# A change to a kernel

A Trainium2 kernel in Tile for eight cores. Each change is traced through the code before it is run; then its result is given, and at the end why.

## The inputs

From the reference program:

~~~python
D_MODEL = 1024
BATCH = 1
SEQ = 1024
DEPTH = 2
CTX_LEN = 256
GRID_W = 64
BLOCK = 128
WINDOW = 128
RET_HEADS = 4
RET_DK = 128
RET_DV = 128
RET_W = RET_HEADS * RET_DV
HEAD_DIM = 64
WIN_Q_HEADS = 8
WIN_KV_HEADS = 2
AX_Q_HEADS = 8
AX_KV_HEADS = 2
WIN_W = WIN_Q_HEADS * HEAD_DIM
AX_W = AX_Q_HEADS * HEAD_DIM
ROPE_BASE = 10000.0
EPS = 1e-6
NEG = -1e30
IN_SIZES = (RET_HEADS * RET_DK, RET_HEADS * RET_DK, RET_W, RET_W,
            WIN_W, WIN_KV_HEADS * HEAD_DIM, WIN_KV_HEADS * HEAD_DIM, WIN_W,
            AX_W, AX_KV_HEADS * HEAD_DIM, AX_KV_HEADS * HEAD_DIM, AX_W,
            3 * D_MODEL)
IN_W = sum(IN_SIZES)
kernel_name = 'hybrid_retention_window_axial_dit_block'
_drawn_inputs = setup_float32
def setup_float32(seed: int = 0) -> dict:
    key = jax.random.key(0)
    ks = jax.random.split(key, 20)
    f32 = jnp.float32
    nrm = lambda k, shp: jax.random.normal(k, shp, f32)
    base_decay = 1.0 - 2.0 ** (-5.0 - jnp.arange(RET_HEADS, dtype=f32))
    base_logit = jnp.log(base_decay / (1.0 - base_decay))
    return {
        'x': nrm(ks[0], (BATCH, SEQ, D_MODEL)),
        'c': nrm(ks[1], (BATCH, D_MODEL)),
        'ctx': nrm(ks[2], (BATCH, CTX_LEN, D_MODEL)),
        'c_ctx': nrm(ks[3], (D_MODEL,)),
        'norm_w': 1.0 + 0.02 * nrm(ks[4], (DEPTH, D_MODEL)),
        'w_mod': nrm(ks[5], (DEPTH, D_MODEL, 3 * D_MODEL)) * (0.5 * D_MODEL ** -0.5),
        'b_mod': 0.01 * nrm(ks[6], (DEPTH, 3 * D_MODEL)),
        'w_in': nrm(ks[7], (DEPTH, D_MODEL, IN_W)) * D_MODEL ** -0.5,
        'ret_decay_fwd': base_logit[None] + 0.05 * nrm(ks[8], (DEPTH, RET_HEADS)),
        'ret_decay_bwd': base_logit[None] + 0.05 * nrm(ks[9], (DEPTH, RET_HEADS)),
        'win_sink': 0.5 * nrm(ks[10], (DEPTH, WIN_Q_HEADS)),
        'ax_q_gain': 1.0 + 0.02 * nrm(ks[11], (DEPTH, HEAD_DIM)),
        'ax_k_gain': 1.0 + 0.02 * nrm(ks[12], (DEPTH, HEAD_DIM)),
        'w_proj_ret': nrm(ks[13], (DEPTH, RET_W, D_MODEL)) * RET_W ** -0.5,
        'w_proj_win': nrm(ks[14], (DEPTH, WIN_W, D_MODEL)) * WIN_W ** -0.5,
        'w_proj_ax': nrm(ks[15], (DEPTH, AX_W, D_MODEL)) * AX_W ** -0.5,
        'w_out': nrm(ks[16], (DEPTH, D_MODEL, D_MODEL)) * D_MODEL ** -0.5,
        'final_norm_w': 1.0 + 0.02 * nrm(ks[17], (D_MODEL,)),
    }
def setup_float32(seed=0):
    import zlib
    import numpy as np
    out = dict(_drawn_inputs(seed))
    spreads = {}
    factors = {'norm_w': 8.0,
     'b_mod': 6.82,
     'win_sink': 8.0,
     'ax_q_gain': 8.0,
     'ax_k_gain': 8.0,
     'final_norm_w': 2.876}
    for name, (base, spread) in spreads.items():
        noise = np.random.default_rng([zlib.crc32(name.encode()), seed]).standard_normal(out[name].shape)
        drawn = base * np.exp(spread * noise) if base else spread * noise
        out[name] = __import__('jax').numpy.asarray(drawn.astype(out[name].dtype))
    for name, factor in factors.items():
        out[name] = (out[name] * factor).astype(out[name].dtype)
    return out
def setup_inputs():
    return {k: jnp.asarray(v).astype(jnp.bfloat16) for k, v in setup_float32(0).items()}
~~~

## The kernel

This version passes the check below. Parts that the changes do not touch are left out, as marked.

~~~python
import numpy as np
import ml_dtypes
from concourse import bass, mybir
F32 = mybir.dt.float32
BF = mybir.dt.bfloat16
FH = mybir.dt.float16
AF = mybir.ActivationFunctionType
OP = mybir.AluOpType
AX = mybir.AxisListType
ALL8 = ("core_a", "core_b", "hbm")
EPS = 1e-6
GROUPS = [list(range(8))]
C_RQ, C_RK, C_RV, C_RG = 0, 512, 1024, 1536
C_WQ, C_WK, C_WG = 2048, 2560, 2816
C_AQ, C_AK, C_AG = 3328, 3840, 4096
C_MG = 4608
def input_shard_spec():
    return {
        "x": (None, ALL8, None),
        "ctx": (None, ALL8, None),
        "w_mod": (None, None, ALL8),
    }
# ... lines 23 to 81 left out
    def words(a, dt):
        return np.ascontiguousarray(a.astype(dt)).view(f32)
# ... lines 84 to 89 left out
def kernel(tc, ins, outs):
# ... lines 91 to 100 left out
    with ExitStack() as es:
# ... lines 102 to 104 left out
        pp = es.enter_context(tc.psum_pool(name="pp", bufs=4))
        ps = es.enter_context(tc.psum_pool(name="ps", bufs=2))
        cur = [None]
        def stage(name):
            if cur[0] is not None:
                cur[0].__exit__(None, None, None)
            cur[0] = nc.named_scope(name) if name else None
            if name:
                cur[0].__enter__()
        def ct(shape, dt, name, tag=None):
            return cp.tile(shape, dt, name=name, tag=tag or name)
        def f32t(name):
            return wk.tile([128, 512], F32, name=name, tag="F", bufs=6)
        def fht(name, dt=FH):
            return wk.tile([128, 512], dt, name=name, tag="H", bufs=6)
        def wt(shape, dt, name, bufs=1, tag=None):
            return wk.tile(shape, dt, name=name, tag=tag or name, bufs=bufs)
        def ppt(dt=F32, name="ppt"):
            return pp.tile([128, 512 if dt == F32 else 1024], dt, name=name, tag="pp")
        def s2t(name="s2"):
            return ps.tile([128, 2, 512], F32, name=name, tag="s2")
        def tt(eng, out, a, b, op):
            return eng.tensor_tensor(out, a, b, op)
        stage("loads")
        xc_tok = wp.tile([128, 8, 512], BF, name="xc_tok", tag="w")
# ... lines 130 to 134 left out
        wmod = [wp.tile([128, 8, 512], BF, name="wmod0", tag="w"), None]
# ... lines 136 to 142 left out
        def wchunk(parts, name):
            w = wp.tile([128, 8, 512], BF, name=name, tag="w")
            off = 0
            for l, a, b in parts:
                nc.sync.dma_start(
                    out=w[:, :, off:off + b - a],
                    in_=ins["w_in"][l].rearrange("(k p) n -> p k n", p=128)[:, :, a:b],
                )
                off += b - a
            return w
# ... lines 153 to 198 left out
        th = ct([128, 16], F32, "th")
        act.activation(th[:], cT, AF.Tanh, scale=0.5)
        sil = ct([128, 16], F32, "sil")
        dve.scalar_tensor_tensor(sil[:], th[:], 1.0, cT, OP.add, OP.mult)
# ... lines 203 to 208 left out
        def load_vec():
            pk = ppt(BF)
            pe.transpose(pk[:, 0:68], pack[0:68, :], identb[0:68, 0:68])
            dve.tensor_copy(vec[:], pk[:, 0:68])
# ... lines 213 to 230 left out
        def do_mod_fin(l, rb):
            rv = rb[:].rearrange("p r (t c) -> p (r t) c", c=2)
            tt(dve, modg[l][:], rv, vec[:, l * 24:l * 24 + 24].unsqueeze(2).to_broadcast([128, 24, 2]), OP.add)
            A = ct([128, 8, 2], F32, f"modA{l}")
            dve.tensor_scalar(A[:], modg[l][:, 8:16, :], 1.0, None, OP.add)
            tt(dve, A[:], A[:], vec[:, 48 + 8 * l:56 + 8 * l].unsqueeze(2).to_broadcast([128, 8, 2]), OP.mult)
            gt = ct([128, 8, 2], F32, f"modG{l}")
            dve.tensor_scalar(gt[:], modg[l][:, 16:24, :], 0.25, None, OP.mult)
            return A, modg[l][:, 0:8, :], gt
# ... lines 240 to 243 left out
        for q4 in range(4):
            pt = ppt(BF)
            ptv = pt[:, 0:320].rearrange("p (k t) -> p k t", t=160)
            ks = slice(q4 * 2, q4 * 2 + 2)
            for k in range(2):
# ... lines 249 to 255 left out
        wmod[1] = wp.tile([128, 8, 512], BF, name="wmod1", tag="w")
# ... lines 257 to 266 left out
        def late_consts():
            dve.tensor_copy(mask4c[:].rearrange("p (h q) -> p h q", h=4), mask4[:, :, 0:32])
            tt(dve, sk32[:].rearrange("p l g h -> p l (g h)"), sinkbc[:].rearrange("p (l x) -> p l x", l=2), hot8.unsqueeze(1).to_broadcast([128, 2, 8]), OP.mult)
            dve.tensor_reduce(sc32[:], sk32[:], AX.X, OP.add)
            dve.tensor_copy(sinkcol[:], sc32[:])
            dve.tensor_reduce(sink8[:], sc32[:], AX.X, OP.add)
            dve.tensor_scalar(sink8[:], sink8[:], 8.0, None, OP.mult)
            dve.tensor_scalar(sinkbc8[:], sinkbc[:], 8.0, None, OP.mult)
        fd = deque()
        def decay_tables(l):
            if l == 0:
                late_consts()
                dve.tensor_copy(av[:], avec[:])
                act.activation(lg[:], av[:], AF.Abs)
                act.activation(lg[:], lg[:], AF.Exp, scale=-1.0)
                act.activation(lg[:], lg[:], AF.Ln, bias=one_t[:])
                dve.tensor_scalar(av[:], av[:], 0.0, None, OP.min)
                tt(dve, lg[:], av[:], lg[:], OP.subtract)
            L = ct([128, 8], F32, f"L{l}")
            dve.tensor_copy(L[:].rearrange("p (d h) -> p d h", d=2), lg[:].rearrange("p (d l h) -> p d l h", d=2, l=2)[:, :, l, :])
            kd = ct([128, 2, 2, 4], F32, f"kd{l}")
            for ty in range(2):
                for d in range(2):
                    act.activation(kd[:, ty, d, :], L[:, d * 4:d * 4 + 4], AF.Exp, scale=tcol[:, ty * 2 + d:ty * 2 + d + 1])
            gam = ct([128, 2, 8], F32, f"gam{l}")
            act.activation(gam[:, 0, :], L[:], AF.Exp, scale=128.0)
            act.activation(gam[:, 1, :], L[:], AF.Exp, scale=32.0)
            gs = ct([128, 2, 2, 4], F32, f"gs{l}")
            tt(dve, gs[:].rearrange("p a b c -> p (a b) c"), gam[:].rearrange("p a (d h) -> p (a d) h", d=2),
               hot.unsqueeze(1).to_broadcast([128, 4, 4]), OP.mult)
            gsel = ct([128, 4], F32, f"gsel{l}")
            dve.tensor_reduce(gsel[:], gs[:].rearrange("p a b c -> p (a b) c"), AX.X, OP.add)
            srow = None
            if l == 0:
# ... lines 301 to 304 left out
            D = ct([128, 2, 4, 128], FH, f"D{l}")
            qd = ct([128, 2, 4, 160], FH, f"qd{l}")
            for d in range(2):
                for h in range(4):
                    i = d * 4 + h
                    fd.append(lambda d=d, h=h, i=i: act.activation(qd[:, d, h, :], qrow[:, d, :], AF.Exp, scale=L[:, i:i + 1]))
            for d in range(2):
                for h in range(4):
                    i = d * 4 + h
                    fd.append(lambda d=d, h=h, i=i: act.activation(D[:, d, h, :], diff[:, d, :], AF.Exp, scale=L[:, i:i + 1]))
                fd.append(lambda d=d: tt(pool, D[:, d], D[:, d], keep[:, d].unsqueeze(1).to_broadcast([128, 4, 128]), OP.mult))
            return D, qd, kd, gsel, srow
        def regroup(t0, nt, dst, src):
            out = []
            for g in range(2):
                a, b = max(t0, 2 * g), min(t0 + nt, 2 * g + 2)
                if a >= b:
                    continue
                for odd in range(2):
                    h0 = 2 * (a - 2 * g) + odd
                    h1 = 2 * (b - 1 - 2 * g) + odd + 1
                    out.append((dst[g * 64:g * 64 + 64, h0:h1:2], src[odd * 64:odd * 64 + 64, a - t0:b - t0]))
            return out
        def scols(w, base, t):
            return w[:, :, base + t * 128:base + (t + 1) * 128]
        def proj(out, wap, hs, n0, n1):
            n = len(hs) * 8
            i = 0
            for k in range(8):
                for h in hs:
                    pe.matmul(out, lhsT=wap[:, k], rhs=h[:, k, n0:n1], start=(i == 0), stop=(i == n - 1))
                    i += 1
        def h_sq(xt, k0, nk, n, sq):
            act.activation(sq[:, k0:k0 + nk, 0:n], xt[:, k0:k0 + nk, 0:n], AF.Square)
        def h_rstd(sq, n):
            m = ppt()
            for k in range(8):
                pe.matmul(m[:, 0:n], lhsT=ones_b[:], rhs=sq[:, k, 0:n], start=(k == 0), stop=(k == 7))
            r = wt([128, 160], F32, "rst")
            act.activation(r[:, 0:n], m[:, 0:n], AF.Ln, scale=1.0 / 1024, bias=eps_t[:])
            act.activation(r[:, 0:n], r[:, 0:n], AF.Exp, scale=-0.5)
            return r
        def layer(l, xT, sqx, wts):
            first = l == 0
            Q = 160 if first else 128
            NC = 6 if first else 4
            NW = NC // 2
            A, Bv, Gt = mod[l]
            fa, fb = deque(), deque()
            def fill(q, n=1):
                for _ in range(n):
                    if q:
                        q.popleft()()
            def v3(ap, b):
                return ap.rearrange("p (a b) -> p a b", b=b)
# ... lines 360 to 366 left out
            for k0 in (0, 4):
                ks = slice(k0, k0 + 4)
                tt(dve, xr[:, ks], xT[:, ks], rst[:].unsqueeze(1).to_broadcast([128, 4, 160]), OP.mult)
                for k in range(k0, k0 + 4):
                    for cc, (t0, t1) in enumerate(((0, 128), (128, 160))):
# ... lines 372 to 377 left out
                        if first or k % 2:
                            act.activation(hh[:, k, t0:t1], xr[:, k, t0:t1], AF.Identity, scale=a_, bias=b_)
                        if first or k % 2 == 0:
                            dve.tensor_scalar((xr if first else hh)[:, k, t0:t1], xr[:, k, t0:t1], a_, b_, OP.mult, OP.add)
# ... lines 382 to 384 left out
            def head_sq(src, m):
                sq = (f32t("hr_sqf") if first else fht("hr_sq", BF))[:, 0:m]
                act.activation(sq, src, AF.Square)
                return sq
            def head_rms(src, sq, m, gain):
                mp = ppt()
                pe.matmul(mp[:, 0:m], lhsT=(blk32[:] if first else blk), rhs=sq, start=True, stop=True)
                r = f32t("hr_r")[:, 0:m]
                act.activation(r, mp[:, 0:m], AF.Ln, bias=eps_t[:])
                act.activation(r, r, AF.Exp, scale=-0.5)
                xn = f32t("hr_x")[:, 0:m]
                dve.scalar_tensor_tensor(xn, src, gain, r, OP.mult, OP.mult)
                return xn
            def rope1(src, m):
                xh = fht("r_xh")[:, 0:m]
                act.copy(xh, src)
                xl = None
                if first:
                    xl = fht("r_xl")[:, 0:m]
                    tt(dve, xl, src, xh, OP.subtract)
                return src, xh, xl
            def rope2(pre, nt, n, dst_hi, dst_lo, t0=None):
# ... lines 407 to 434 left out
                for d_, s_ in regroup(t0, nt, dst_hi, yh):
                    dve.tensor_copy(d_, s_)
            def ret_units(w, n, scale, name):
                o = wt([128, 4, 160], FH, name)
                def unit(t0):
                    p_ = ppt()
                    for t in range(2):
                        proj(p_[:, t * n:(t + 1) * n], scols(w, 0, t0 + t), [hh], 0, n)
                    act.activation(o[:, t0:t0 + 2, 0:n], v3(p_[:, 0:2 * n], n), AF.Copy, scale=scale)
                fa.append(lambda: unit(0))
                fa.append(lambda: unit(2))
                return o
# ... lines 447 to 449 left out
            GQ = 3 if first else 4
            def gate(w, name, swap):
                G = wt([128, 4, 160], FH, name)
                def unit(t0, nt):
# ... lines 454 to 458 left out
                    th = v3(fht("g_th")[:, 0:m], Q)
                    act.activation(th, pv, AF.Tanh, scale=0.5)
                    if not swap:
                        dve.scalar_tensor_tensor(G[:, t0:t0 + nt, 0:Q], th, 1.0, pv, OP.add, OP.mult)
# ... lines 463 to 472 left out
            def mg_unit(n0, nt):
                if not tm:
                    tm.append(wt([128, 24, 160], FH, "tm"))
                m = nt * Q
                p_ = ppt()
                for t in range(nt):
                    n = n0 + t
                    proj(p_[:, t * Q:(t + 1) * Q], scols(wts[f"mg{n // 4}"], 0, n % 4), [hh], 0, Q)
                act.activation(tm[0][:, n0:n0 + nt, 0:Q], v3(p_[:, 0:m], Q), AF.Tanh, scale=0.5)
            Gw = gate(wts["wg"], "Gw", True)
            Ga = gate(wts["ag"], "Ga", True)
# ... lines 484 to 521 left out
            def qP(nm, i):
                p_ = s2t()[:, 0, :] if nm == "w" else ppt()[:]
                for t in range(step):
                    proj(p_[:, t * Q:(t + 1) * Q], scols(wts[nm + "q"], 0, i * step + t), hs, 0, Q)
                return p_[:, 0:m]
            def qS2(nm, i, pre):
                hi, lo = qs[nm]
                rope2(pre, step, Q, hi[:, :, 0:Q], lo[:, :, 0:Q] if first else None, i * step)
            def ret_rope(x, n, name):
# ... lines 531 to 537 left out
                for d in range(2):
                    o = wt([128, 4, 160], FH, f"{name}{d}")
                    t2 = wt([128, 4, 160], FH, "rr_t2")
                    t1 = wt([128, 4, 160], FH, "rr_t1")
                    cs = ropeh[:, 2 * d, 0:n].unsqueeze(1).to_broadcast([128, 4, n])
                    sn = ropeh[:, 2 * d + 1, 0:n].unsqueeze(1).to_broadcast([128, 4, n])
                    tt(dve, t1[:, :, 0:n], x[:, :, 0:n], cs, OP.mult)
                    tt(dve, t2[:, :, 0:n], xs[:, :, 0:n], sn, OP.mult)
                    tt(dve, o[:, :, 0:n], t1[:, :, 0:n], t2[:, :, 0:n], OP.add)
                    res.append(o)
                return res
            def v_tok():
                vl = wt([128, 4, 128], FH, "vl")
                vc = wt([32, 4, 128], FH, "vc")
                tp = ppt(FH)
                for h in range(4):
                    pe.transpose(tp[:, h * 128:(h + 1) * 128], rvT[:, h, 0:128], identh)
                for h in range(4):
                    pe.transpose(tp[0:32, 512 + h * 128:640 + h * 128], rvT[:, h, 128:160], identh)
                act.copy(vl[:].rearrange("p a b -> p (a b)"), tp[:, 0:512])
                act.copy(vc[:].rearrange("p a b -> p (a b)"), tp[0:32, 512:1024])
                return vl, vc
# ... lines 560 to 652 left out
            pool.tensor_copy(kcx[:], eb[:, 1:9, :, 128:160].rearrange("p r c t -> p c r t"))
            kcv = kcx[:].rearrange("p c r t -> p c (r t)")
            full = slice(0, 128)
            def ctx_ap(comp, u, psl):
                return kcv[psl, comp, u * 128:(u + 1) * 128]
            def values(name, tiles):
                n = len(tiles)
                V = wt([128, n, 128], FH, "V" + name)
                for t0 in range(0, n, 8):
                    nt = min(8, n - t0)
                    tp = ppt(FH)
                    for t in range(nt):
                        pe.transpose(tp[:, t * 128:(t + 1) * 128], tiles[t0 + t], identh)
                    act.copy(V[:, t0:t0 + nt], v3(tp[:, 0:nt * 128], 128))
                return V
            def gs(g):
                return slice(g * 64, g * 64 + 64)
            class Br:
                pass
            def branch(win, q, G, name):
                b = Br()
                b.win, (b.qh, b.ql), b.G, b.name = win, q, G, name
                b.c0 = 0 if win else NW
                if win:
                    b.tiles = [nb[:, i, NW - 1, :] for i in range(3)] + [ctx_ap(NW - 1, u, full) for u in range(2)]
                else:
                    b.tiles = [eb[:, 1 + r, NC - 1, 0:128] for r in range(8)] + [ctx_ap(NC - 1, u, full) for u in range(2)]
                b.nk = len(b.tiles)
                b.nlat = b.nk - 2
                b.og = wt([128, 4, 160], FH, "og" + name, tag="rv" if win else "rq")
                return b
            def key(b, j, part, gsl):
                if j >= b.nlat:
                    return ctx_ap(b.c0 + part, j - b.nlat, gsl)
                if b.win:
                    return nb[gsl, j, part, :]
                return eb[gsl, 1 + j, b.c0 + part, 0:128]
            def max_steps(b):
                mx = wt([128, 2, 4, 3], F32, "mx" + b.name)
                b.mx = mx
                def q_(g, h):
                    return b.qh[gs(g), h, 0:128]
                def ctxk(g, u0, u1):
                    return kcv[gs(g), b.c0, u0 * 32:u1 * 32]
                def run(emit, outs, two):
                    if two:
                        s = s2t()
                        tiles = [s[:, 0, :], s[:, 1, :]]
                    else:
                        tiles = [ppt(name="mxp")[:], ppt(name="mxp")[:]]
                    emit(tiles)
                    if two:
                        sv, ov = outs(s[:], None)
                        dve.tensor_reduce(ov, sv, AX.X, OP.max)
                    else:
                        for g in range(2):
                            sv, ov = outs(tiles[g], g)
                            dve.tensor_reduce(ov, sv, AX.X, OP.max)
                def split(ap, g, nh):
                    if g is None:
                        return ap.rearrange("p g (h k) -> p g h k", h=nh) if nh > 1 else ap
                    return ap.rearrange("p (h k) -> p h k", h=nh) if nh > 1 else ap
                steps = []
                if b.win:
                    def wmask(ts):
                        for g in range(2):
                            sv = v3(ts[g][:, 0:384], 128)
                            pe.matmul(sv[:, 0:3:2], lhsT=identb[:], rhs=masks[:, 0:2, :], start=True, stop=False, skip_group_check=True)
                    def wstep(h, s):
                        def emit(ts):
                            for g in range(2):
                                sv = v3(ts[g][:, 0:384], 128)
                                pe.matmul(sv[:, 0:3:2], lhsT=q_(g, h), rhs=nb[gs(g), 0:3:2, 0, :], start=False, stop=True, skip_group_check=True)
                            for g in range(2):
                                pe.matmul(ts[g][:, 128:256], lhsT=q_(g, h), rhs=nb[gs(g), 1, 0, :], start=True, stop=True, skip_group_check=True)
                            for g in range(2):
                                pe.matmul(ts[g][:, 384:512], lhsT=q_(g, h), rhs=ctxk(g, 0, 4), start=True, stop=True, skip_group_check=True)
                        emit([s[:, 0, :], s[:, 1, :]])
                        dve.tensor_reduce(mx[:, :, h, 0], s[:], AX.X, OP.max)
                    def cstep(two):
                        def emit(ts):
                            for h in range(4):
                                for g in range(2):
                                    pe.matmul(ts[g][:, h * 128:(h + 1) * 128], lhsT=q_(g, h), rhs=ctxk(g, 4, 8), start=True, stop=True,
                                              skip_group_check=True)
                        run(emit, lambda ap, g: (split(ap, g, 4), mx[:, :, :, 1] if g is None else mx[:, g, :, 1]), two)
                    def wpair(h):
                        ss_ = [s2t(), s2t()]
                        for s in ss_:
                            wmask([s[:, 0, :], s[:, 1, :]])
                        for i in range(2):
                            wstep(h + i, ss_[i])
                    steps.append(lambda two: wpair(0))
                    steps.append(lambda two: wpair(2))
                    steps.append(cstep)
                    dve.tensor_copy(mx[:, :, :, 2], sinkbc8[:, l * 8:l * 8 + 8].rearrange("p (g h) -> p g h", g=2))
                else:
                    def astep(h, c, two):
                        def emit(ts):
                            for g in range(2):
                                pe.matmul(ts[g], lhsT=q_(g, h), rhs=eb[gs(g), 1 + 4 * c:5 + 4 * c, b.c0, 0:128], start=True, stop=True,
                                          skip_group_check=True)
                        run(emit, lambda ap, g: (ap, mx[:, :, h, c] if g is None else mx[:, g, h, c:c + 1]), two)
                    def cstep(hp, two):
                        def emit(ts):
                            for i in range(2):
                                for g in range(2):
                                    pe.matmul(ts[g][:, i * 256:(i + 1) * 256], lhsT=q_(g, hp * 2 + i), rhs=ctxk(g, 0, 8),
                                              start=True, stop=True, skip_group_check=True)
                        run(emit, lambda ap, g: (split(ap, g, 2), mx[:, :, hp * 2:hp * 2 + 2, 2] if g is None else mx[:, g, hp * 2:hp * 2 + 2, 2]), two)
                    for h in range(4):
                        for c in range(2):
                            steps.append(lambda two, h=h, c=c: astep(h, c, two))
                    for hp in range(2):
                        steps.append(lambda two, hp=hp: cstep(hp, two))
                return steps
            def max_diag(b):
                mw = wt([128, 2, 64], BF, "mw" + b.name)
                pool.memset(mw[:], 0.0)
                dve.tensor_reduce(mw[:, :, 0:4], b.mx[:], AX.X, OP.max, negate=True)
                return mw
            def max_diag2(b, mw):
                tp = ppt(BF)
                pe.transpose(tp[:, 0:128], mw[:].rearrange("p a b -> p (a b)"), identb[:])
                b.md = wt([128, 4, 128], BF, "md" + b.name)
                tt(dve, b.md[:], tp[:, 0:128].unsqueeze(1).to_broadcast([128, 4, 128]), mask4[:, :, 0:128], OP.mult)
            def smm(b, s_ap, j, g, rsl, mdv, fresh):
                gsl = gs(g)
                pe.matmul(s_ap, lhsT=key(b, j, 0, gsl), rhs=b.qh[gsl, :, rsl], start=fresh, stop=False, skip_group_check=True)
                if first:
                    pe.matmul(s_ap, lhsT=key(b, j, 0, gsl), rhs=b.ql[gsl, :, rsl], start=False, stop=False, skip_group_check=True)
                    pe.matmul(s_ap, lhsT=key(b, j, 1, gsl), rhs=b.qh[gsl, :, rsl], start=False, stop=False, skip_group_check=True)
                pe.matmul(s_ap, lhsT=ones_b[gsl, :], rhs=mdv[gsl], start=False, stop=True, skip_group_check=True)
            def smm2(b, aps_, j, rsl, mdv, fresh):
                def each(f):
                    for g in range(2):
                        f(aps_[g], gs(g))
                each(lambda s_, x: pe.matmul(s_, lhsT=key(b, j, 0, x), rhs=b.qh[x, :, rsl], start=fresh, stop=False, skip_group_check=True))
                if first:
                    each(lambda s_, x: pe.matmul(s_, lhsT=key(b, j, 0, x), rhs=b.ql[x, :, rsl], start=False, stop=False, skip_group_check=True))
                    each(lambda s_, x: pe.matmul(s_, lhsT=key(b, j, 1, x), rhs=b.qh[x, :, rsl], start=False, stop=False, skip_group_check=True))
                each(lambda s_, x: pe.matmul(s_, lhsT=ones_b[x, :], rhs=mdv[x], start=False, stop=True, skip_group_check=True))
            def finish(b, op_ap, dp_ap, mdv, csl, nq):
                rc = f32t("a_rc")[:, 0:4 * nq]
                if b.win:
                    sk = ppt()
                    for g in range(2):
                        gsl = gs(g)
                        pe.matmul(sk[gsl, 0:4 * nq], lhsT=ones_b[gsl, 0:64], rhs=mdv[gsl], start=True, stop=False, skip_group_check=True)
                        pe.matmul(v3(sk[gsl, 0:4 * nq], nq), lhsT=ones_b[gsl, 0:64], rhs=sd[gsl, :, csl],
                                  start=False, stop=True, skip_group_check=True)
                    ek = f32t("a_ek")[:, 0:4 * nq]
                    act.activation(ek, sk[:, 0:4 * nq], AF.Exp, scale=0.125)
                    tt(dve, ek, dp_ap, ek, OP.add)
                    dp_ap = ek
                if b.win and nq == 128:
                    dve.reciprocal(rc, ek)
                else:
                    act.activation(rc, dp_ap, AF.Ln)
                    act.activation(rc, rc, AF.Exp, scale=-1.0)
                rcv = v3(rc, nq)
                tt(dve, rcv, rcv, b.G[:, :, csl], OP.mult)
                tt(dve, b.og[:, :, csl], v3(op_ap, nq), rcv, OP.mult)
            def key_loop(b, between, before):
                pend = []
                op_, dp_ = ppt(name="o_ps"), ppt(name="d_ps")
                def pv_mm(j, pt):
                    for g in range(2):
                        pe.matmul(op_[gs(g), :], lhsT=b.V[:, j, gs(g)], rhs=pt[:, g, :], start=(j == 0), stop=(j == b.nk - 1), skip_group_check=True)
                    for g in range(2):
                        pe.matmul(dp_[gs(g), :], lhsT=ones_h[:], rhs=pt[:, g, :], start=(j == 0), stop=(j == b.nk - 1), skip_group_check=True)
                for j0 in range(0, b.nk, 2):
                    js = list(range(j0, min(j0 + 2, b.nk)))
                    ts_ = [s2t() for _ in js]
                    for j, s in zip(js, ts_):
                        if b.win and j in (0, 2):
                            for g in range(2):
                                pe.matmul(v3(s[:, g, :], 128), lhsT=identb[:],
                                          rhs=masks[:, 2 + j // 2, :].unsqueeze(1).to_broadcast([128, 4, 128]),
                                          start=True, stop=False, skip_group_check=True)
                    pts = []
                    for j, s in zip(js, ts_):
                        before(j)
                        smm2(b, [v3(s[:, g, :], 128) for g in range(2)], j, slice(0, 128), b.md, not (b.win and j in (0, 2)))
                        pt = wt([128, 2, 512], FH, "PT", bufs=4)
                        act.activation(pt[:], s[:], AF.Exp, scale=0.125)
                        pts.append((j, pt))
                    before(None)
                    for p__ in pend:
                        pv_mm(*p__)
                    for j in js:
                        between(j)
                    pend = pts
                for p__ in pend:
                    pv_mm(*p__)
                return lambda: finish(b, op_[:], dp_[:], b.md[:], slice(0, 128), 128)
            def ctx_queries(b):
                cs = slice(128, 160)
                qc = wt([128, 4, 32], FH, "qc")
                pool.tensor_copy(qc[:], b.qh[:, :, cs])
                s = s2t()
                for g in range(2):
                    pe.matmul(s[:, g, 0:256], lhsT=qc[gs(g)].rearrange("p h q -> p (h q)"), rhs=kcv[gs(g), b.c0, :], start=True, stop=True)
                mxc = wt([128, 2], F32, "mxc")
                dve.tensor_reduce(mxc[:], s[:, :, 0:256], AX.X, OP.max)
                if b.win:
                    tt(dve, mxc[:], mxc[:], srow[:], OP.max)
                mw = wt([128, 2, 64], BF, "mwc")
                pool.memset(mw[:], 0.0)
                dve.tensor_scalar(mw[:, :, 0], mxc[:], -1.0, None, OP.mult)
                yield
                tp = ppt(BF)
                pe.transpose(tp[:, 0:128], mw[:].rearrange("p a b -> p (a b)"), identb[:])
                mdc = wt([128, 128], BF, "mdc")
                dve.tensor_copy(mdc[:], tp[:, 0:128])
                yield
                s = s2t()
                for u in range(2):
                    smm2(b, [s[:, g, u * 128:(u + 1) * 128] for g in range(2)], b.nlat + u, cs, mdc[:], True)
                pt = v3(fht("PTc")[:], 256)
                act.activation(pt, s[:, :, 0:256], AF.Exp, scale=0.125)
                yield
                od = ppt(name="od_c")
                for u in range(2):
                    for g in range(2):
                        pe.matmul(od[gs(g), 0:128], lhsT=b.V[:, b.nlat + u, gs(g)], rhs=pt[:, g, u * 128:(u + 1) * 128], start=(u == 0), stop=(u == 1), skip_group_check=True)
                    for g in range(2):
                        pe.matmul(od[gs(g), 128:256], lhsT=ones_h[:], rhs=pt[:, g, u * 128:(u + 1) * 128], start=False, stop=(u == 1), skip_group_check=True)
                finish(b, od[:, 0:128], od[:, 128:256], mdc[:], cs, 32)
            bw = branch(True, qs["w"], Gw, "w")
            ba = branch(False, qs["a"], Ga, "a")
            bw.V = values("w", bw.tiles)
            ba.V = values("a", ba.tiles)
            def grow_unit():
                grow = wt([128, 2, 4, 128], FH, "grow", tag="kl")
                dgs = wt([128, 8, 128], FH, "dgs", tag="PT", bufs=4)
                for k in range(8):
                    dve.tensor_scalar(dgs[:, k], identh, Gt[:, k, 0:1], None, OP.mult)
                for hf in range(2):
                    p_ = ppt()
                    pe.matmul(p_[:], lhsT=ones_h2[:], rhs=dgs[:, hf * 4:hf * 4 + 4].rearrange("p a b -> p (a b)"), start=True, stop=True)
                    act.copy(grow[:, hf].rearrange("p a b -> p (a b)"), p_[:])
                end["g"] = grow[:].rearrange("p a b c -> p a (b c)")
                fw = wt([128, 2, 512], BF, "fw", tag="kc")
                nc.sync.dma_start(out=fw[:].rearrange("p a b -> p (a b)"), in_=ins["final_norm_w"][:].partition_broadcast(128))
                end["w"] = fw
            if not first:
                fb.append(grow_unit)
            stage(f"L{l}_scan")
            def scan():
                rb = wt([128, 8, 2, 2, 64], FH, "rb", bufs=2, tag="st")
                rs_ = wt([128, 2, 64], F32, "rs_")
                for d in range(2):
                    order = list(range(8)) if d == 0 else list(range(7, -1, -1))
                    seq = [(1, r) for r in order] + [(0, r) for r in order]
                    pool.memset(rb[:, order[0], 1, d, :], 0.0)
                    for (t_, r_), (tn, rn) in zip(seq[:-1], seq[1:]):
                        gcol = 0 if t_ == 0 else 2
                        pool.tensor_scalar(rs_[:, d, :], rb[:, r_, t_, d, :], gsel[:, gcol + d:gcol + d + 1], None, OP.mult)
                        tt(pool, rb[:, rn, tn, d, :], rs_[:, d, :], sb[:, r_, t_, d, :], OP.add)
                rr = ct([128, 8, 2, 2, 64], FH, f"rr{l}", "rr")
                with tc.collective(replica_groups=GROUPS, shared_outs=[rr[:].rearrange("p r t d v -> p r (t d v)")], sems=1) as cc:
                    dst = rr[:].rearrange("p r t d v -> p r (t d v)")
                    cc.remote_dma_broadcast_einops(dst, rb[:].rearrange("p r t d v -> p r (t d v)"), remote_sem=cc.sems[0],
                                                   rearrange="R p S f -> S p R f")
                    cc.wait_inc(cc.sems[0], 16, acquire=[dst])
                return rr
            stage(f"L{l}_attw")
            for i, stp in enumerate(max_steps(bw)):
                stp(True)
                if i < 2:
                    fill(fb)
            mw = max_diag(bw)
            fill(fb)
            rr = scan()
            fill(fb)
            max_diag2(bw, mw)
            asteps = deque(max_steps(ba))
            def bt_w(j):
                fill(fb)
                fill(fd, 7)
            def bf_w(j):
                if asteps:
                    asteps.popleft()(False)
            fin = key_loop(bw, bt_w, bf_w)
            while asteps:
                asteps.popleft()(False)
            mw = max_diag(ba)
            fin()
            fill(fb)
            max_diag2(ba, mw)
            while fb:
                fill(fb)
                fill(fd, 4)
            fill(fd, 99)
            qdec = []
            for d in range(2):
                o = wt([128, 4, 160], FH, f"qdec{d}")
                tt(pool, o[:, :, 0:Q], qr[d][:, :, 0:Q], qd[:, d, :, 0:Q], OP.mult)
                qdec.append(o)
            act.preload_act_table_set("natural_log_exp_and_others")
            rp = wt([128, 8, 2, 2, 64], FH, "rp", bufs=2, tag="st")[:].rearrange("p (t d h1) a b v -> p t d (h1 a) b v", t=2, d=2)
            for ty in range(2 if first else 1):
                for d in range(2):
                    pool.tensor_copy(rp[:, ty, d], rr[:, :, ty, d, :].rearrange("p (h f) v -> p h f v", f=2))
            rpv = rp.rearrange("p t d h f v -> p t d h (f v)")
            ogr = wt([128, 4, 160], FH, "ogr", tag="rk")
            def ret_out(np_, csl, nq, vt, ty):
                n4 = 4 * nq
                Am = []
                for d in range(2):
                    p_ = ppt()
                    pv = v3(p_[0:np_, 0:n4], nq)
                    for h in range(4):
                        pe.matmul(pv[:, h], lhsT=kr[d][:, h, csl], rhs=qr[d][:, h, csl], start=True, stop=True, skip_group_check=True)
                    a_ = v3(fht(f"rA{d}")[:], 128)
                    tt(dve, a_[0:np_, :, 0:nq], pv, D[0:np_, d, :, 0:nq], OP.mult)
                    Am.append(a_)
                yield
                op_ = ppt(name="o_psr")
                for h in range(4):
                    ov = op_[:, h * nq:(h + 1) * nq]
                    pe.matmul(ov, lhsT=rpv[:, ty, 0, h], rhs=qdec[0][:, h, csl], start=(h == 0), stop=False, skip_group_check=True)
                    pe.matmul(ov, lhsT=rpv[:, ty, 1, h], rhs=qdec[1][:, h, csl], start=False, stop=False, skip_group_check=True)
                for h in range(4):
                    ov = op_[:, h * nq:(h + 1) * nq]
                    for d in range(2):
                        pe.matmul(ov, lhsT=vt[0:np_, h], rhs=Am[d][0:np_, h, 0:nq], start=False, stop=(d == 1), skip_group_check=True)
                sq = fht("rt_sq", BF)[:, 0:n4]
                act.activation(sq, op_[:, 0:n4], AF.Square)
                yield
                mp = ppt()
                pe.matmul(mp[:, 0:n4], lhsT=ones_b[:], rhs=sq, start=True, stop=True)
                r = f32t("rt_r")[:, 0:n4]
                act.activation(r, mp[:, 0:n4], AF.Ln, scale=1.0 / 128, bias=eps_t[:])
                act.activation(r, r, AF.Exp, scale=-0.5)
                rv3 = v3(r, nq)
                tt(pool, rv3, rv3, Gr[:, :, csl], OP.mult)
                tt(dve, ogr[:, :, csl], v3(op_[:, 0:n4], nq), rv3, OP.mult)
            rl = ret_out(128, slice(0, 128), 128, vl, 0)
            if first:
                cw, ca = ctx_queries(bw), ctx_queries(ba)
                rc_ = ret_out(32, slice(128, 160), 32, vc, 1)
                ev = {0: [cw, rl], 1: [cw, rc_], 2: [cw, ca], 3: [cw, ca], 4: [ca], 5: [ca], 6: [rl], 7: [rl], 8: [rc_], 9: [rc_]}
            else:
                ev = {2: [rl], 4: [rl], 6: [rl]}
            def bt_a(j):
                for g_ in ev.get(j, ()):
                    next(g_, None)
            fin = key_loop(ba, bt_a, lambda j: None)
            fin()
            stage(f"L{l}_merge")
            if not first:
                end["x"] = s2t()
                for k in range(8):
                    pe.transpose(end["x"][:, k // 4, (k % 4) * 128:(k % 4) * 128 + 128], xT[:, k, 0:128], ident32)
            tm_ = tm[0]
            mg = wt([128, 8, 160], FH, "mg", tag="hl")
            groups = [(n0, min(GQ, 8 - n0)) for n0 in range(0, 8, GQ)]
            accs = {}
            def mproj(bi, og, n0, nt):
                p_ = ppt()
                for t in range(nt):
                    for kc in range(4):
                        pe.matmul(p_[:, t * Q:(t + 1) * Q], lhsT=wts[f"p{bi}"][:, kc, (n0 + t) * 128:(n0 + t + 1) * 128], rhs=og[:, kc, 0:Q],
                                  start=(kc == 0), stop=(kc == 3))
                tmp = v3(f32t("mrg")[:, 0:nt * Q], Q)
                dve.scalar_tensor_tensor(tmp, tm_[:, bi * 8 + n0:bi * 8 + n0 + nt, 0:Q], 1.0, v3(p_[:, 0:nt * Q], Q), OP.add, OP.mult)
                return tmp
            for n0, nt in groups:
                accs[n0] = mproj(1, bw.og, n0, nt)
            for n0, nt in groups:
                tt(pool, accs[n0], accs[n0], mproj(0, ogr, n0, nt), OP.add)
            for n0, nt in groups:
                tt(dve, mg[:, n0:n0 + nt, 0:Q], accs[n0], mproj(2, ba.og, n0, nt), OP.add)
            stage(f"L{l}_out")
            if not first:
                p_ = s2t()
                for kc in range(8):
                    for hf in range(2):
                        pe.matmul(p_[:, hf, :], lhsT=mg[:, kc, 0:128], rhs=wts[f"o{kc // 4}"][:, kc % 4, hf * 512:(hf + 1) * 512],
                                  start=(kc == 0), stop=(kc == 7))
                return p_
            sqn = wt([128, 8, 160], BF, "sq")
            for n0, nt in groups:
                p_ = ppt()
                pv = v3(p_[:, 0:nt * Q], Q)
                for kc in range(8):
                    for t in range(nt):
                        pe.matmul(pv[:, t], lhsT=wts[f"o{kc // 4}"][:, kc % 4, (n0 + t) * 128:(n0 + t + 1) * 128], rhs=mg[:, kc, 0:Q],
                                  start=(kc == 0 and t == 0), stop=(kc == 7), skip_group_check=True)
                for t in range(nt):
                    n = n0 + t
                    dve.scalar_tensor_tensor(xT[:, n, 0:128], pv[:, t, 0:128], Gt[:, n, 0:1], xT[:, n, 0:128], OP.mult, OP.add)
                    if first:
                        dve.scalar_tensor_tensor(xT[:, n, 128:160], pv[:, t, 128:160], Gt[:, n, 1:2], xT[:, n, 128:160], OP.mult, OP.add)
                h_sq(xT, n0, nt, Q, sqn)
            return sqn
        def w_layer(l, wkv):
            W = {}
            W["kv"] = wkv if wkv is not None else wchunk([(l, C_WK, C_WK + 256), (l, C_AK, C_AK + 256)], "w_kv")
            for n, c in (("rk", C_RK), ("wq", C_WQ), ("aq", C_AQ), ("rv", C_RV), ("rq", C_RQ), ("wg", C_WG), ("ag", C_AG), ("rg", C_RG)):
                W[n] = wchunk([(l, c, c + 512)], "w_" + n)
            for i in range(6):
                W[f"mg{i}"] = wchunk([(l, C_MG + 512 * i, C_MG + 512 * (i + 1))], f"w_mg{i}")
            for bi, nm in ((1, "w_proj_win"), (2, "w_proj_ax"), (0, "w_proj_ret")):
                w = wp.tile([128, 4, 1024], BF, name=f"w_p{bi}", tag="w")
                if bi == 0:
                    nc.sync.dma_start(out=w[:], in_=ins[nm][l].rearrange("(k p) n -> p k n", p=128))
                else:
                    for g in range(2):
                        nc.sync.dma_start(out=w[g * 64:(g + 1) * 64], in_=ins[nm][l, g * 256:(g + 1) * 256].rearrange("(t d) n -> d t n", d=64))
                W[f"p{bi}"] = w
            for i in range(2):
                w = wp.tile([128, 4, 1024], BF, name=f"w_o{i}", tag="w")
                nc.sync.dma_start(out=w[:], in_=ins["w_out"][l, i * 512:(i + 1) * 512].rearrange("(k p) n -> p k n", p=128))
                W[f"o{i}"] = w
            return W
        W0 = w_layer(0, w_kv0)
        dec = [None, None]
        end = {}
        sq1 = layer(0, xT, sq0, W0)
        W1 = w_layer(1, None)
        end = {}
        p_ = layer(1, xT, sq1, W1)
        stage("final")
        y = [f32t("y") for _ in range(2)]
        ss = ct([128, 2], F32, "ss")
        for hf in range(2):
            tt(dve, y[hf][:], p_[:, hf, :], end["g"][:, hf, :], OP.mult)
            tt(dve, y[hf][:], y[hf][:], end["x"][:, hf, :], OP.add)
            act.activation(fht("ysq", BF)[:], y[hf][:], AF.Square, accum_out=ss[:, hf:hf + 1])
        rs = ct([128, 1], F32, "rs")
        tt(dve, rs[:], ss[:, 0:1], ss[:, 1:2], OP.add)
        act.activation(rs[:], rs[:], AF.Ln, scale=1.0 / 1024, bias=eps_t[:])
        act.activation(rs[:], rs[:], AF.Exp, scale=-0.5)
        yt = [fht("yt", BF) for _ in range(2)]
        yall = ct([128, 2, 8, 512], BF, "yall", "eb")
        with tc.collective(replica_groups=GROUPS, shared_outs=[yall[:]], sems=2) as cc:
            for hf in range(2):
                dve.scalar_tensor_tensor(yt[hf][:], y[hf][:], rs[:, 0:1], end["w"][:, hf, :], OP.mult, OP.mult)
                cc.remote_dma_broadcast_einops(yall[:, hf], yt[hf][:], remote_sem=cc.sems[hf], repeat="R p f -> S p R f")
            for hf in range(2):
                cc.wait_inc(cc.sems[hf], 16, acquire=[yall[:, hf]])
        for hf in range(2):
            nc.sync.dma_start(out=outs[0][0].rearrange("(r p) (u f) -> u p r f", p=128, u=2)[hf], in_=yall[:, hf])
        stage(None)
~~~

## The check

Each version is built for the chip and then run in the instruction-level simulator with its race detector on. The run must end, and the outputs must be finite and agree with the reference within bounds. A version can fail by a data race, a semaphore race, a deadlock, NaN or inf, wrong values, a read of memory that it has not written, or a refusal by the build. The simulator fills memory that was never written with NaN and refuses most reads of bytes that still belong to an earlier tile. Tile gives a tile its slot at its first write; tiles of one tag take their slots in the order in which the code first writes them, while other ready work may be reordered; a deadlock over slots is found when the kernel is built.

## Change 1, to the kernel above

~~~diff
--- before.py
+++ after.py
@@ -850,27 +850,29 @@
                 cs = slice(128, 160)
                 qc = wt([128, 4, 32], FH, "qc")
                 pool.tensor_copy(qc[:], b.qh[:, :, cs])
-                s = s2t()
+                mxc = wt([128, 2], F32, "mxc" + b.name)
+                cs_ = [ppt(name="cs") for _ in range(2)]
                 for g in range(2):
-                    pe.matmul(s[:, g, 0:256], lhsT=qc[gs(g)].rearrange("p h q -> p (h q)"), rhs=kcv[gs(g), b.c0, :], start=True, stop=True)
-                mxc = wt([128, 2], F32, "mxc")
-                dve.tensor_reduce(mxc[:], s[:, :, 0:256], AX.X, OP.max)
+                    pe.matmul(cs_[g][:, 0:256], lhsT=qc[gs(g)].rearrange("p h q -> p (h q)"), rhs=kcv[gs(g), b.c0, :], start=True, stop=True)
+                for g in range(2):
+                    dve.tensor_reduce(mxc[:, g:g + 1], cs_[g][:, 0:256], AX.X, OP.max)
                 if b.win:
                     tt(dve, mxc[:], mxc[:], srow[:], OP.max)
-                mw = wt([128, 2, 64], BF, "mwc")
+                mw = wt([128, 2, 64], BF, "mwc" + b.name)
                 pool.memset(mw[:], 0.0)
                 dve.tensor_scalar(mw[:, :, 0], mxc[:], -1.0, None, OP.mult)
                 yield
                 tp = ppt(BF)
                 pe.transpose(tp[:, 0:128], mw[:].rearrange("p a b -> p (a b)"), identb[:])
-                mdc = wt([128, 128], BF, "mdc")
+                mdc = wt([128, 128], BF, "mdc" + b.name)
                 dve.tensor_copy(mdc[:], tp[:, 0:128])
                 yield
-                s = s2t()
+                cs_ = [ppt(name="cs") for _ in range(2)]
                 for u in range(2):
-                    smm2(b, [s[:, g, u * 128:(u + 1) * 128] for g in range(2)], b.nlat + u, cs, mdc[:], True)
+                    smm2(b, [cs_[g][:, u * 128:(u + 1) * 128] for g in range(2)], b.nlat + u, cs, mdc[:], True)
                 pt = v3(fht("PTc")[:], 256)
-                act.activation(pt, s[:, :, 0:256], AF.Exp, scale=0.125)
+                for g in range(2):
+                    act.activation(pt[:, g, :], cs_[g][:, 0:256], AF.Exp, scale=0.125)
                 yield
                 od = ppt(name="od_c")
                 for u in range(2):
@@ -938,9 +940,9 @@
             while asteps:
                 asteps.popleft()(False)
             mw = max_diag(ba)
-            fin()
             fill(fb)
             max_diag2(ba, mw)
+            fin()
             while fb:
                 fill(fb)
                 fill(fd, 4)
@@ -993,7 +995,7 @@
             if first:
                 cw, ca = ctx_queries(bw), ctx_queries(ba)
                 rc_ = ret_out(32, slice(128, 160), 32, vc, 1)
-                ev = {0: [cw, rl], 1: [cw, rc_], 2: [cw, ca], 3: [cw, ca], 4: [ca], 5: [ca], 6: [rl], 7: [rl], 8: [rc_], 9: [rc_]}
+                ev = {0: [cw, rl], 2: [cw, rc_, ca], 4: [cw, ca, rl], 6: [cw, ca, rl], 8: [ca, rc_]}
             else:
                 ev = {2: [rl], 4: [rl], 6: [rl]}
             def bt_a(j):
@@ -1001,6 +1003,8 @@
                     next(g_, None)
             fin = key_loop(ba, bt_a, lambda j: None)
             fin()
+            if first:
+                next(rc_, None)
             stage(f"L{l}_merge")
             if not first:
                 end["x"] = s2t()
~~~

### Trace

1. The diff, hunk by hunk.
- `ctx_queries`: both `s = s2t()` tiles (tag `s2`, 2 slots) become pairs `cs_ = [ppt(name="cs") for _ in range(2)]` (tag `pp`, 4 slots). The single reduce and single Exp become two each. `mxc`, `mwc` and `mdc` get per-branch tags.
- After the window key loop: `fin()` moves below `fill(fb)` and `max_diag2(ba, mw)`. This touches how long `o_ps` and `d_ps` of `bw` hold `pp` slots.
- `ev` for the first layer is rewritten: the `cw`, `ca`, `rl` and `rc_` segments run at even `j` only.
- After the second `fin()`, one extra `next(rc_, None)` runs when `first`.

2. Do the new score tiles hold the right shapes and banks? A `ppt()` is [128, 512] F32, which is 2 KiB per partition, one bank. For g = 0 and 1 the matmul writes `cs_[g][:, 0:256]`: stationary `qc[gs(g)]` is 64 by 128, moving `kcv` is 64 by 256. The two g use different row groups and write different tiles. The Trainium skill's PSUM page forbids two row tiles in one bank at once; here the banks differ. `mxc[:, g:g + 1]` is [128, 1], filled for both g before the `srow` max and the multiply by -1.0. Closed by the separate `cs_` entries.

3. Does the second pair lose a partial sum when `smm2` runs twice in one bank? For u = 0, `smm2` runs its groups over columns 0:128 of each `cs_[g]` and ends with `ones_b`. For u = 1, the first matmul has `start=True` and clears the bank's written-bits, but not its data. Columns 0:128 already have their full sum, so nothing later adds there. Columns 128:256 start fresh. The Exp then reads 0:256 for each g into `pt[:, g, :]`, and `pt` is `v3(fht("PTc")[:], 256)`, [128, 2, 256]. Every byte read has been written.

4. Do the renamed tags collide? The new ones are `mxcw`, `mxca`, `mwcw`, `mwca`, `mdcw`, `mdca`. The printed neighbours are `mxw`, `mxa`, `mww`, `mwa`, `mdw`, `mda`. None coincide. names only small tiles: growth is a few hundred bytes per partition. With the interleaved `cw` and `ca`, each branch now keeps its own `mdc`.

5. The moved `fin()`. At that point `o_ps` and `d_ps` of `bw` hold two `pp` slots. `max_diag2(ba, mw)` takes a third for `tp` and frees it after the `md` product. `finish` for `bw` then takes `sk` as the third. The units in `fb` are partly left out (`gate`, `unit`), but `bt_w` already runs `fill(fb)` with these two tiles open, and `md` is read only by the later loop. No printed line gives a fault here.

6. Now `pp` slots through the second loop, `b = ba`, `nk` = 8 + 2 = 10, first layer. `o_ps` and `d_ps` are first written by `pv_mm(0, ...)`, which comes in the trip j0 = 2, because `pend` is empty in trip 0. Segments by call:
- `cw`: (1) `cs` pair; (2) `tp`; (3) `cs` pair and `PTc`; (4) `od`, then `finish`, which for `b.win` takes `sk = ppt()`.
- `ca`: the same, without `sk`.
- `rl` and `rc_`: (1) two `p_`; (2) `o_psr`, kept across the yield; (3) `mp`, then the last read of `o_psr`.

Trip j0 = 0, j = 0: `cw`1 takes two and frees both; `rl`1 takes two and frees both. None stays open.
Trip j0 = 2, j = 2: `o_ps` and `d_ps` open (2). `cw`2 needs 3; `rc_`1 needs 4 at peak; `ca`1 needs 4 at peak. After it: 2.
Trip j0 = 4, j = 4, list `[cw, ca, rl]`: `cw`3 peaks at 4 and frees; `ca`2 needs 3 and frees; `rl`2 opens `o_psr`. After it: `o_ps`, `d_ps`, `o_psr`, 3 open.
Trip j0 = 6, j = 6, list `[cw, ca, rl]`: `cw`4 opens `od`, 4 open. Then `finish(bw, ...)` asks for `sk`, a fifth.

7. Can any of the four be released before `sk` is written?
- `od`: its denominators are read by `tt(dve, ek, dp_ap, ek, OP.add)`, where `ek` is the Exp of `sk`. Its numerators are read after that by the `og` product. Both need `sk`.
- `o_psr` of `rl`: its last read is `tt(dve, ogr[:, :, csl], v3(op_[:, 0:n4], nq), rv3, OP.mult)`. `rv3` comes from `mp = ppt()`, a `pp` tile first written after `sk` in code order (and after `ca`3's `cs` pair). It cannot be first written ahead of `sk`.
- `o_ps` and `d_ps`: their last reads are in `finish(ba, ...)`, after the loop.

8. Could reordering bring `finish(ba)` forward? The remaining score and `pv_mm` work uses tags `s2` and `PT`, neither blocked by `pp`. But `finish(ba)` first writes `rc = f32t("a_rc")`, tag `F`. In code order, tag `F` has `a_ek` of `cw`4 first (written from `sk`), then its `a_rc`, then `rt_r` of `rl`, and only later the `a_rc` of `ba`. Tiles of one tag are first written in code order, so `ba`'s `a_rc` waits on `a_ek`, which waits on `sk`. The escape is closed and the cycle is complete: `sk` waits for a slot, and all four holders wait for `sk`.

9. Is the slot model consistent with the version that passes? The old `ev` ran `cw`4 at j = 3, with `rl` at 0, 6, 7 and `rc_` at 1, 8, 9. At j = 3 the open tiles are `o_ps`, `d_ps`, `od` and `sk`: exactly 4. At j = 7: `o_ps`, `d_ps`, `o_psr`, `mp`: 4. The old order peaks exactly at the limit, so the count agrees with `bufs=4`. The new order moves `rl`2 ahead of `cw`4 and adds one.

10. The remaining places. At j = 8, `ca`4 opens `od`, 3 open with `rl` gone, and has no `sk`; `rc_`2 opens `o_psr`. After `fin()`, `rc_`3 runs by the added `next`, so all three `rc_` segments are called: j = 2, j = 8, then the last. `cw` and `ca` get four calls each and `rl` three, so no segment is lost. Tag `H` at j = 4 holds the two `rA` of `rl`, the two of `rc_` and `PTc` of `cw`, 5 of 6. `rt_sq` makes 6. At j = 6 the `rA` pair of `rl` is already released. Layer 1 does not reach these generators except `rl`.

11. Weighing. Values, shapes, banks and names of the new context code hold. The fault is the fifth `pp` tile at j = 6 in layer 0: `sk` is needed while `o_ps`, `d_ps`, `o_psr` and `od` are held, and every release depends on `sk`, directly for `od`, through `pp` order or `F` order for the others. It does not depend on the schedule. The forecast is a deadlock over slots, found while the kernel is built, before any value is computed.

Verdict before the run: it deadlocks (chance of passing: 4 in 100).

### Result

The version deadlocked.

~~~text
concourse.bass_interp.DeadlockException: Deadlock detected!
Tile sd_2822 (needed by I-2823, InstTensorScalarPtr from kernel.py::649) is waiting for a slot of tag 'sd' (without tag= or offset=, a tile's tag is its name) of pool 'work' (bufs=1); all of that tag's slots are held by sd_1064.
Tile w_wq_2281 (needed by I-2282, InstDMACopy from kernel.py::147) is waiting for a slot of tag 'w' of pool 'wts' (bufs=7); all of that tag's slots are held by w_kv_2276, w_o0_293, w_o1_295, w_p0_291, w_p1_285, w_p2_288, w_rk_2279.
Tile ppt_1934 (needed by I-1935, InstMatmult from kernel.py::801) is waiting for a slot of tag 'pp' of pool 'pp' (bufs=4); all of that tag's slots are held by d_ps_1710, o_ps_1709, o_psr_1875, od_c_1924.
If the tiles on a line above must be live at the same time, raise bufs= for their tag or give some of them another tag.
Core 0, ins I-1936, InstMatmult from kernel.py::802 deadlocked waiting for instruction I-1935, InstMatmult from kernel.py::801 to start in instruction I-1936
Core 0, ins I-1937, InstMatmult from kernel.py::801 deadlocked waiting for instruction I-1935, InstMatmult from kernel.py::801 to start in instruction I-1937
Core 0, ins I-1937, InstMatmult from kernel.py::801 deadlocked waiting for instruction I-1936, InstMatmult from kernel.py::802 to start in instruction I-1937
Core 0, ins I-1938, InstMatmult from kernel.py::802 deadlocked waiting for instruction I-1935, InstMatmult from kernel.py::801 to start in instruction I-1938
Core 0, ins I-1938, InstMatmult from kernel.py::802 deadlocked waiting for instruction I-1936, InstMatmult from kernel.py::802 to start in instruction I-1938
Core 0, ins I-1940, InstActivation from kernel.py::805 deadlocked waiting for instruction I-1938, InstMatmult from kernel.py::802 to complete in instruction I-1940
Core 0, ins I-1940, InstActivation from kernel.py::805 deadlocked waiting for instruction I-1935, InstMatmult from kernel.py::801 to complete in instruction I-1940
[cut]
~~~

## Trying a fix

Steps 6 to 8 of the trace found this fault: `ppt_1934` at line 801 is `sk`, refused beside `o_ps_1709`, `d_ps_1710`, `o_psr_1875` and `od_c_1924`. The repair must open `rl`'s `o_psr` only after `cw`'s last segment; the `ev` line sets that order.

~~~diff
--- before.py
+++ after.py
@@ -996,5 +996,5 @@
                 cw, ca = ctx_queries(bw), ctx_queries(ba)
                 rc_ = ret_out(32, slice(128, 160), 32, vc, 1)
-                ev = {0: [cw, rl], 2: [cw, rc_, ca], 4: [cw, ca, rl], 6: [cw, ca, rl], 8: [ca, rc_]}
+                ev = {0: [cw, rl], 2: [cw, rc_, ca], 4: [cw, ca], 6: [cw, ca, rl], 8: [rl, ca, rc_]}
             else:
                 ev = {2: [rl], 4: [rl], 6: [rl]}
~~~

At j = 6, `od` and `sk` make four `pp` tiles, then `ca`'s pair makes four, then `o_psr` leaves three. At j = 8 `rl` takes `mp` as the fourth and frees both before `ca` and `rc_` open theirs. The new risk is tag `H`: at j = 6 four `rA` tiles, `PTc` of `ca` and `rt_sq` make exactly six. Every generator still gets all its calls, so a pass is likely, unless the deadlock hid another fault. Chance of passing: 90 in 100.

The patched version passed the check.

The patched version passed, so every other hunk of the change ran with it, though none was tested alone; it was not run on a chip. The patch cures the fault: `rl` opens `o_psr` only after `cw` has ended. It gives up the earlier placing of `rl`, whose second and third calls each come one even `j` later. Putting `rl` first in the failing list at 6 would by the count also do, because `rl`'s third call would free `o_psr` before `od` and `sk` are opened; no run tested it. So opening `o_psr` only after `cw`'s last segment is one repair and not, as the text before the run has it, the only one. The six tiles of tag `H` counted there are an overcount: the Square that first writes `rt_sq` reads `o_psr` after the matmuls that last read `rl`'s `rA` pair, so `rt_sq` never needs a slot beside that pair.

## Why change 1 failed

The rule that decides the case comes from Tile's stated slot order and the four slots of `pp`: a tile kept across a `yield` holds its slot until its last read, which is written in a later segment of its generator. If a call written before that segment needs one tile more than the tag has left, and none of the tag's holders can be released without that tile, whether by data or by the order of first writes, no order of the ready work helps. The original `ev` was protected because `cw` ended at j = 3, before `rl`'s second call at j = 6.

On a chip. The build stops while the instructions are being ordered, so no program exists and nothing reaches a chip.

The trace in hindsight. The forecast was right, by the real cause. Step 6 decided it, and step 7 showed that none of the holders can release before `sk`. Step 8 closed the reordering escape through tag `F`; the message neither names that tag nor contradicts it. Step 5 touches left-out lines of `gate` and says so; the failing build already got past the first `finish`. Step 10 overcounts tag `H` with its sixth tile, for the same reason as the count before the patched run; this does no harm, because the limit is not passed either way. The value and bank checks in steps 2 to 4 were not settled by the failing result. They hold in the patched version, which passed with those lines unchanged.

To carry over. When interleaved generators are rescheduled over a tag with few slots, recount at each call the tiles held across a `yield` plus the enclosing loop's open tiles, and add every tile that the resumed segment needs before it can release one.
